# A change to a kernel

A Trainium2 kernel in raw Bass. Each change is traced through the code before it is run; then its result is given, and at the end why.

## The inputs

From the reference program:

~~~python
D_MODEL = 1024
BATCH = 1
SEQ = 512
DEPTH = 2
DEC_BATCH = 8
DEC_SEQ = 8
PAST_LEN = 256
PAGE_SIZE = 128
HEAD_DIM = 64
CONV_K = 4
RMS_EPS = 1e-6
MLP_HIDDEN = 4 * D_MODEL
QUERY_BLOCK = 128
N_AB = (DEPTH + 1) // 2
N_CD = DEPTH // 2
SSM_HEADS = D_MODEL // 64
SSM_HEAD_DIM = 64
SSM_INNER = SSM_HEADS * SSM_HEAD_DIM
SSM_GROUPS = 2
SSM_STATE = 128
SSM_CONV_DIM = SSM_INNER + 2 * SSM_GROUPS * SSM_STATE
SSM_CHUNK = 128
NSA_HEADS = D_MODEL // 64
NSA_KV_HEADS = 2
NSA_REP = NSA_HEADS // NSA_KV_HEADS
NSA_BLOCK = 64
NSA_TOPK = 16
NSA_WINDOW = 512
NSA_CMP_HIDDEN = 256
GDN_HEADS = D_MODEL // 128
GDN_HEAD_DIM = 128
GDN_WIDTH = GDN_HEADS * GDN_HEAD_DIM
GDN_CHUNK = 64
DIL_PATTERNS = ((128, 1), (512, 4), (2048, 16))
DIL_GROUPS = len(DIL_PATTERNS)
DIL_HEADS_PER_GROUP = 8
AB_IN = SSM_INNER + SSM_CONV_DIM + SSM_HEADS + NSA_HEADS * HEAD_DIM + 6 * NSA_KV_HEADS * HEAD_DIM + 3 * NSA_HEADS
AB_MIX = SSM_INNER + NSA_HEADS * HEAD_DIM
NEG = -1e30
~~~

The reference program's inputs, by name, type and shape:

~~~text
x_prompt: float32 [1, 512, 1024]
x_sample: float32 [8, 8, 1024]
cache_ssm_conv: float32 [1, 8, 3, 1536]
state_ssm: float32 [1, 8, 16, 64, 128]
cache_nsa_kv: float32 [1, 20, 128, 4, 2, 64]
cache_nsa_win_kv: float32 [1, 8, 256, 2, 2, 64]
cache_gdn_conv: float32 [1, 8, 3, 3072]
state_gdn: float32 [1, 8, 8, 128, 128]
cache_dil0_kv: float32 [1, 8, 128, 2, 8, 64]
cache_dil1_kv: float32 [1, 8, 256, 2, 8, 64]
cache_dil2_kv: float32 [1, 8, 256, 2, 8, 64]
page_table: int32 [8, 2]
norm_mix_pre: float32 [2, 1024]
norm_mix_post: float32 [2, 1024]
norm_mlp_pre: float32 [2, 1024]
norm_mlp_post: float32 [2, 1024]
mlp_w1: float32 [2, 1024, 4096]
mlp_w2: float32 [2, 4096, 1024]
ab_w_in: float32 [1, 1024, 4416]
ab_w_out: float32 [1, 2048, 1024]
ssm_conv_w: float32 [1, 4, 1536]
ssm_conv_b: float32 [1, 1536]
ssm_dt_bias: float32 [1, 16]
ssm_a_log: float32 [1, 16]
ssm_d: float32 [1, 16]
ssm_norm_w: float32 [1, 1024]
nsa_pe_k: float32 [1, 64, 64]
nsa_pe_v: float32 [1, 64, 64]
nsa_ck_w1: float32 [1, 4096, 256]
nsa_ck_w2: float32 [1, 256, 64]
nsa_cv_w1: float32 [1, 4096, 256]
nsa_cv_w2: float32 [1, 256, 64]
cd_w_in: float32 [1, 1024, 8720]
cd_w_out: float32 [1, 1536, 1024]
gdn_conv_w: float32 [1, 4, 3072]
gdn_dt_bias: float32 [1, 8]
gdn_a_log: float32 [1, 8]
gdn_norm_w: float32 [1, 128]
~~~

## The kernel

This version passes the check below. Parts that the changes do not touch are left out, as marked.

~~~python
from contextlib import ExitStack, contextmanager
import numpy as np
import concourse.bass as bass
from concourse import mybir
F32 = mybir.dt.float32
F32R = mybir.dt.float32r
I32 = mybir.dt.int32
ALU = mybir.AluOpType
ACT = mybir.ActivationFunctionType
AX = mybir.AxisListType
P = 128
D = 1024
# ... lines 13 to 16 left out
NT = SEQ // P
TT = NT + 1
# ... lines 19 to 34 left out
GH = 8
# ... lines 36 to 46 left out
QW = 256
TILES = [(t, P if t < NT else TS) for t in range(TT)]
class Ctx:
    pass
class Chain:
    def __init__(self, eng, sem):
        self.eng, self.sem, self.n = eng, sem, 0
    def __call__(self, ins):
        ins.then_inc(self.sem, 1)
        self.n += 1
        self.eng.wait_ge(self.sem, self.n)
    def mark(self, ins):
        ins.then_inc(self.sem, 1)
        self.n += 1
    def join(self):
        self.eng.wait_ge(self.sem, self.n)
@contextmanager
def stage(nc, *names):
    at = nc.next_id()
    sems = [nc.alloc_semaphore(f"{name}_{at}") for name in names]
    with nc.Block(no_gpsimd_drain=True) as block:
        yield (block, *sems)
    nc.clear_and_free_semaphores(sems)
    nc.all_engine_barrier()
def bc(ap, axis, n):
    u = ap.unsqueeze(axis)
    shape = list(u.shape)
    shape[axis] = n
    return u.to_broadcast(shape)
# ... lines 76 to 82 left out
    K.at = {}
# ... lines 84 to 146 left out
    K.chunks = plan
    K.end, K.split_at, K.split_chunks = [], [], []
    done = 0
    for n, (_, _, units, split, _) in enumerate(plan):
# ... lines 151 to 155 left out
    K.hi_sent = K.lo_sent = 0
# ... lines 157 to 160 left out
    K.high_slot, K.high_free, held = [], [], {}
    for i, n in enumerate(K.split_chunks):
        at = i % (HIGHS + 2) if n in wide else i % HIGHS
# ... lines 164 to 171 left out
    at = K.high_slot[i]
# ... lines 173 to 211 left out
def inv_rms(act, K, ss, n, summed, count, link):
    act.wait_ge(summed, count)
    act.activation(ss, ss, ACT.Ln, scale=1.0 / n, bias=K.eps[0:ss.shape[0], :]).then_inc(link, 1)
    act.wait_ge(link, 1)
    return act.activation(ss, ss, ACT.Exp, scale=-0.5)
def half_of(b):
    return slice(b * HALF, (b + 1) * HALF)
def first_norm(nc, K, HW):
    XS = K.YT[:, 0:KT, :].rearrange("p k n -> p (k n)").rearrange("p (t d) -> p t d", t=TT)
    table = K.table
    with ExitStack() as ctx:
        SQ = ctx.enter_context(nc.sbuf_tensor("fn_sq", [P, 2, TOK], F32))
        SS = ctx.enter_context(nc.sbuf_tensor("fn_ss", [P, TOK], F32))
        RS = ctx.enter_context(nc.sbuf_tensor("fn_rs", [P, TOK], F32))
# ... lines 226 to 331 left out
        rows, n = TILES[at][1], wh.shape[2]
        x = slice(at * P, at * P + rows)
        last = split_products(pe, K.PS[0:rows, 2 * pair, 0:n],
                              [((K.HH[:, k, x], K.HTr[:, k, x]), (wh[:, k, :], wl[:, k, :])) for k in range(KT)])
    return last
def project(nc, K, name, units, masks=None, sync=None):
# ... lines 338 to 341 left out
    first = K.end[units[0][0] - 1]
# ... lines 343 to 384 left out
def initialise(nc, K):
    with ExitStack() as ctx:
        def tmp(name, shape, dt=I32):
            return ctx.enter_context(nc.sbuf_tensor(name, shape, dt))
# ... lines 389 to 455 left out
class SampleMasks:
    def __init__(self, nc, ctx, rows, groups):
        self.rows, self.groups = rows, groups
        self.own, self.own2, self.own3 = (ctx.enter_context(nc.sbuf_tensor(f"i{rows}_own{i}", [P, 15, NS], I32)) for i in range(3))
        self.step = ctx.enter_context(nc.sbuf_tensor(f"i{rows}_row", [P, 1], I32))
        self.drawn, self.link = (ctx.enter_context(nc.semaphore(f"{n}{rows}")) for n in ("own_drawn", "own_link"))
# ... lines 462 to 465 left out
        do = Chain(dve, self.link)
# ... lines 467 to 489 left out
class LevelMasks:
    def __init__(self, nc, ctx):
        self.diff, self.xr, self.fi, self.pi, self.t1, self.t2, self.lo = (
            ctx.enter_context(nc.sbuf_tensor(f"l_{n}", [P, P], I32)) for n in ("diff", "xr", "fi", "pi", "t1", "t2", "lo"))
        self.drawn, self.link = (ctx.enter_context(nc.semaphore(n)) for n in ("level_drawn", "level_link"))
# ... lines 495 to 499 left out
        do = Chain(dve, self.link)
# ... lines 501 to 508 left out
class DilatedMasks:
    def __init__(self, nc, ctx):
        def tmp(name, shape):
            return ctx.enter_context(nc.sbuf_tensor(f"j_{name}", shape, I32))
        self.diff, self.t1, self.t2 = (tmp(n, [P, P]) for n in ("diff", "t1", "t2"))
        self.step, self.half = tmp("step", [P, 1]), tmp("half", [P, 1])
        self.key, self.kd, self.kd2 = (tmp(n, [P, PAST]) for n in ("key", "kd", "kd2"))
        self.hm = tmp("hm", [P, 2])
        self.sample = SampleMasks(nc, ctx, 1, ((0, 1), (1, 4), (2, 16)))
        self.drawn, self.link = (ctx.enter_context(nc.semaphore(n)) for n in ("dil_drawn", "dil_link"))
# ... lines 519 to 527 left out
        do = Chain(dve, self.link)
# ... lines 529 to 559 left out
def load_conv_rows(eng, K, rows, hist_dram, w_dram, b_dram, cols, sem):
    nh = NB * (CONVK - 1)
    for to, at, n in cols:
        eng.dma_start(rows[0:nh, to:to + n], hist_dram[:, :, at:at + n].rearrange("b s c -> (b s) c")).then_inc(sem, 16)
        eng.dma_start(rows[nh:nh + CONVK, to:to + n], w_dram[:, at:at + n]).then_inc(sem, 16)
    if b_dram is not None:
        eng.dma_start(rows[nh + CONVK:nh + CONVK + 1, :], b_dram.unsqueeze(0)).then_inc(sem, 16)
def turn_conv_rows(K, pe, rows, bank, n_ch, n):
    for c in range(n_ch):
        last = pe.transpose(K.PS[:, bank, c * n:(c + 1) * n], rows[0:n, c * P:(c + 1) * P], K.ident[0:n, 0:n])
    return last
def half_projection(K, pe, W, at, pair, b):
    wh, wl = W
# ... lines 573 to 579 stand in the diff
    XW = 2 * (PW + NB * SW)
    XC = work[:, 0:XW].rearrange("p (s n) -> p s n", s=2)
# ... lines 582 to 588 stand in the diff
        @block.sync
        def _(sp):
            fill_ring(K, sp, last_chunk + RING)
        @block.gpsimd
        def _(pool):
            for j in range(2):
                pool.memset(XC[:, j, 0:CONVK - 1], 0.0).then_inc(zeroed, 1)
            pool.memset(SX[:, :, TOK:TP], 0.0).then_inc(zeroed, 1)
            split_low(K, pool, last_chunk + 1)
        @block.tensor
        def _(pe):
            for u in range(n_ch):
                if u % 2 == 0:
                    W = split_wait(K, pe, first + u // 2)
                if u >= pairs:
                    pe.wait_ge(raw_ready, 4 * (u - pairs + 1))
# ... lines 605 to 616 stand in the diff
        @block.scalar
        def _(act):
            for u in range(n_ch):
                if u % 2 == 0:
                    split_high(K, act, first + u // 2 + 1)
                act.wait_ge(K.mm, before + u + 1)
# ... lines 623 to 626 left out
                b = 2 * (u % pairs)
# ... lines 628 to 630 left out
                act.copy(s[:, :, 0:CONVK - 1], HW[:, u, 0:NHIST].rearrange("p (b s) -> p b s", b=NB)).then_inc(raw_ready, 1)
                if 0 <= u - 4 < n_sums:
                    act.wait_ge(summed, u - 3)
                    act.copy(RS[:, u - 4, 0:SEQ], K.PS[:, 6, :])
                    act.copy(RS[:, u - 4, SEQ:TOK], K.PS[:, 7, 0:TS]).then_inc(sum_kept, 1)
                if u >= 1:
                    silu(act, u - 1)
# ... lines 638 to 646 stand in the diff
                dve.wait_ge(raw_ready, 4 * (u + 1))
                s = XC[:, u % 2, PW:].rearrange("p (b s) -> p b s", b=NB)
                dve.tensor_copy(keep[:, u, 0:3], XC[:, u % 2, PW - 3:PW])
                dve.tensor_copy(keep[:, u, 3:27].rearrange("p (b s) -> p b s", b=NB), s[:, :, NS:]).then_inc(kept, 1)
                if u >= 2:
# ... lines 652 to 654 left out
                for i in range(CONVK):
                    w = wT[:, u, i:i + 1]
                    xp, xs = XC[:, u % 2, i:i + SEQ], s[:, :, i:i + NS]
                    if i == 0:
                        if bias:
# ... lines 660 to 665 left out
                    else:
                        dve.wait_ge(tap, n - 1)
                        a = dve.scalar_tensor_tensor(op, xp, w, op, ALU.mult, ALU.add)
                        a.then_inc(tap, 1)
                        dve.wait_ge(tap, n)
# ... lines 671 to 676 stand in the diff
    return last
def store_conv_state(K, sp, rows, out_p, out_s, cols):
    for to, at, n in cols:
        sp.dma_start(out_p[0, :, at:at + n], rows[0:3, to:to + n]).then_inc(K.state_out, 16)
        sp.dma_start(out_s[:, :, at:at + n].rearrange("b s c -> (b s) c"), rows[3:27, to:to + n]).then_inc(K.state_out, 16)
# ... lines 682 to 685 left out
        last = split_products(pe, K.PS[0:n, bank + b, 0:HALF],
                              [((wh[:, k, :], wl[:, k, :]), (K.HH[:, k, half_of(b)], K.HTr[:, k, half_of(b)])) for k in range(KT)])
    return last
def log1p_series(do, dve, x, y, s, q):
    do(dve.tensor_scalar(s, y, 2.0, None, ALU.add))
    do(dve.reciprocal(s, s))
    do(dve.tensor_tensor(s, s, y, ALU.mult))
    do(dve.tensor_tensor(y, s, s, ALU.mult))
    do(dve.memset(q, 2.0 / 17))
    for k in range(7, -1, -1):
        do(dve.tensor_tensor(q, q, y, ALU.mult))
        do(dve.tensor_scalar(q, q, 2.0 / (2 * k + 1), None, ALU.add))
    do(dve.tensor_tensor(q, q, s, ALU.mult))
    do(dve.scalar_tensor_tensor(x, x, 0.0, q, ALU.max, ALU.add))
def ssm(nc, K, HW):
    NCH = SCONV // P
    with ExitStack() as ctx:
        def sb(name, shape):
            return ctx.enter_context(nc.sbuf_tensor(name, shape, F32))
        SX = sb("s_SX", [P, NCH, TP])
        YTF = K.YT[:].rearrange("p k n -> p (k n)")
        Y = YTF[:, KT * TP:].rearrange("p (t d) -> p t d", t=TT)
# ... lines 708 to 712 left out
        sm = [sb(f"s_sm{i}", [P, TT * SH]) for i in range(3)]
        rowp = sb("s_rowp", [P, 3, SH])
        with ExitStack() as c2:
            keep = c2.enter_context(nc.sbuf_tensor("s_keep", [P, NCH, 27], F32))
# ... lines 717 to 720 left out
            with stage(nc, "rows_in", "kept_turned", "kept_out", "padded", "dt_out", "dt_mm", "dve_link", "exp_in", "exp_out",
                       "cum_mm", "cum_out") as (
                    block, rows_in, kept_turned, kept_out, padded, dt_out, dt_mm, dve_link, exp_in, exp_out, cum_mm, cum_out):
                U = TT * SH
# ... lines 725 to 736 left out
                def _(act):
# ... lines 738 to 745 left out
                    act.activation(sm[0][:], sm[0][:], ACT.Exp, scale=-1.0).then_inc(exp_out, 1)
                    split_high(K, act, K.at["dt"] + 1)
                    act.wait_ge(cum_out, 1)
                    act.activation(lf, lf, ACT.Exp).then_inc(exp_out, 1)
                    act.activation(ef, af, ACT.Exp).then_inc(exp_out, 1)
                    act.wait_ge(exp_out, 4)
                @block.tensor
                def _(pe):
                    half_width_products(K, pe, split_wait(K, pe, K.at["dt"]), SH, 0).then_inc(K.mm, 1)
                    turn_kept(K, pe, keep, NCH).then_inc(kept_turned, 1)
                    pe.wait_ge(dt_out, 1)
                    pe.wait_ge(padded, 1)
# ... lines 758 to 760 left out
                    pe.wait_ge(cum_mm, 1)
# ... lines 762 to 767 left out
                def _(dve):
                    do = Chain(dve, dve_link)
# ... lines 770 to 772 left out
                    dve.wait_ge(exp_out, 1)
                    dve.wait_ge(dt_mm, 1)
                    do(dve.tensor_tensor(dt[:], K.PS[:, 2, 0:U].rearrange("p (t h) -> p t h", h=SH),
                                         bc(rowp[:, 1, :], 1, TT), ALU.add))
                    dve.scalar_tensor_tensor(sm[0][:], dtf, -1.0, dtf, ALU.mult, ALU.max).then_inc(exp_in, 1)
                    dve.wait_ge(exp_out, 2)
                    log1p_series(do, dve, dtf, sm[0][:], sm[1][:], sm[2][:])
                    do(dve.tensor_tensor(la[:], dt[:], bc(rowp[:, 0, :], 1, TT), ALU.mult))
                    dve.tensor_scalar(laf, laf, -1.0, None, ALU.mult).then_inc(cum_mm, 1)
                    dve.wait_ge(dt_mm, 2)
                    do(dve.tensor_copy(af, K.PS[:, 3, 0:U]))
# ... lines 784 to 791 stand in the diff
            return ctx.enter_context(nc.sbuf_tensor(name, shape, F32))
        XX = sb("d_xx", [P, 2, D])
        xtok = XX[:, 0, :]
        xd = XX[:, 1, :]
        xdw = sb("d_xdw", [P, D])
        YD = sb("d_YD", [P, D])
        Btok = sb("d_Btok", [P, 256])
        H = sb("d_H", [P, D])
        CTm = sb("d_CTm", [P, 2, NB, TS])
        low = K.YT[:, 0:KT, :].rearrange("p k n -> p (k n)")
        used = SX[:, 0:8, :].rearrange("p c n -> p (c n)")
        h0 = [ap.rearrange("p (q n) -> p q n", n=P) for ap in
              [h0a[:, 0, :], h0a[:, 1, :], low[:, 4096:5120]] + [used[:, b * D:(b + 1) * D] for b in range(NB - 3)]]
        def request_state(ap, b):
            return ap[0, b].rearrange("(q e) p n -> (e p) q n", e=2)
        with ExitStack() as c2:
            UL = low[:, 0:1024].rearrange("p (s h n) -> p s h n", s=2, h=4)
            M = low[:, 1024:5120].rearrange("p (s h n) -> p s h n", s=2, h=SH)
            CB = c2.enter_context(nc.sbuf_tensor("d_CB", [P, 2, P], F32))
            ehl = c2.enter_context(nc.sbuf_tensor("d_ehl", [P, 2, SH], F32))
            with stage(nc, "tr_done", "x_copied", "ul_ready", "yd_ready", "tok_ready", "cb_done", "cb_masked", "r_done", "r_read",
# ... lines 813 to 817 left out
                def decays(hq):
                    return K.PS[:, (7, 4)[hq % 2], :]
# ... lines 820 to 830 left out
                def _(pe):
# ... lines 832 to 853 left out
                    def cumulate(t, hq):
                        n = 4 * t + hq
                        pe.wait_ge(ul_ready, n + 1)
                        if n >= 2:
                            pe.wait_ge(r_read, n - 1)
                        if t >= 2 and hq % 2:
                            pe.wait_ge(h_ready, t - 1)
                        pe.matmul(decays(hq), K.ones[:], UL[:, hq % 2].rearrange("p h n -> p (h n)"),
                                  start=True, stop=True).then_inc(r_done, 1)
# ... lines 863 to 922 left out
                def _(act):
# ... lines 924 to 929 left out
                    def exps(t, hq):
# ... lines 931 to 1007 left out
def ssd_sample(nc, K, Y, la, eacs, xdw, Btok, H, tmp, h0T, CTm, low, h0, request_state):
    HP = SH // 2
    GROUPS = 4
    with ExitStack() as ctx:
# ... lines 1012 to 1016 left out
        with stage(nc, "lax_ready", "bm_ready", "turned", "t_copied", "yoff_done", "cd_mm", "cd_ready", "s_mm", "s_read",
# ... lines 1018 to 1088 left out
            def _(dve):
# ... lines 1090 to 1095 left out
                for n in range(GROUPS * NB // 2):
# ... lines 1097 to 1099 left out
                    if n == GROUPS * NB // 2 - 1:
                        dve.wait_ge(yoff_done, NB)
                        do(dve.tensor_tensor(tmp[0:TS, :].rearrange("p (h q) -> p h q", h=SH),
                                             K.PSF[0:TS, D:2 * D].rearrange("p (h q) -> p h q", h=SH),
                                             bc(eacs[0:TS, NT, :], 2, HD), ALU.mult))
                        dve.tensor_tensor(Y[0:TS, NT, :], Y[0:TS, NT, :], tmp[0:TS, :], ALU.add)
# ... lines 1106 to 1114 left out
            def _(sp):
                sp.wait_ge(h_new, 1)
                sp.dma_start(K.o_ssm_p[0, 0].rearrange("(q e) p n -> (e p) q n", e=2),
                             Hout.rearrange("p (q n) -> p q n", q=HP)).then_inc(K.state_out, 16)
                for i in range(NB // 2):
                    sp.wait_ge(s_read, GROUPS * (i + 1))
# ... lines 1121 to 1139 stand in the diff
            def _(pe):
                for i, (c, t) in enumerate(units):
                    if t == 0:
                        W = split_wait(K, pe, chunk + c)
                    if i >= 4:
                        pe.wait_ge(z_silu, i - 3)
# ... lines 1146 to 1151 stand in the diff
                    n = TILES[t][1]
                    act.wait_ge(K.mm, before + i + 1)
# ... lines 1154 to 1159 stand in the diff
                for i, (c, t) in enumerate(units):
                    n = TILES[t][1]
# ... lines 1162 to 1170 stand in the diff
                block, sq_done, rs_link, rs_done, h_ready, t_done, yt_copied, nw_in):
            @block.scalar
# ... lines 1173 to 1185 stand in the diff
                    if t < TT:
                        dve.tensor_scalar(Y[:, t, :], Y[:, t, :], ss[:, t:t + 1], None, ALU.mult).then_inc(h_ready, 1)
                    if t >= 1:
                        u = t - 1
                        dve.wait_ge(t_done, u + 1)
                        dve.tensor_tensor(K.YT[:, 0:8, u * P:(u + 1) * P],
                                          K.PSF[:, (u % 2) * D:(u % 2) * D + D].rearrange("p (k n) -> p k n", k=KT),
                                          bc(nw[:], 2, P), ALU.mult).then_inc(yt_copied, 1)
            @block.tensor
            def _(pe):
                for t in range(TT):
                    pe.wait_ge(h_ready, t + 1)
                    if t >= 2:
                        pe.wait_ge(yt_copied, t - 1)
                    for k in range(KT):
                        last = pe.transpose(K.PSF[:, (t % 2) * D + k * P:(t % 2) * D + (k + 1) * P],
                                            Y[:, t, k * P:(k + 1) * P], K.ident[:])
                    last.then_inc(t_done, 1)
SCALE = HD ** -0.5
def nsa(nc, K):
    with ExitStack() as ctx:
        def sb(name, shape):
            return ctx.enter_context(nc.sbuf_tensor(name, shape, F32))
# ... lines 1209 to 1229 left out
        units = []
        chunk = K.at["nsa"]
# ... lines 1232 to 1265 left out
        with ExitStack() as c2:
            pe_rows = c2.enter_context(nc.sbuf_tensor("a_pe", [32, 2, P], F32))
            w2 = c2.enter_context(nc.sbuf_tensor("a_w2", [P, 2, 2, HD], F32))
            rows = [c2.enter_context(nc.sbuf_tensor("a_rows", [P, 4096], F32)),
# ... lines 1270 to 1274 left out
def nsa_compress(nc, K, chunk, rows, pe_rows, w2, QT, KV, KTT, KCT, VC, VCZ, PCT, GT):
# ... lines 1276 to 1280 left out
    work = K.HF[:].rearrange("p k n -> p (k n)")
# ... lines 1282 to 1285 left out
    S = work[:, 1024:1536].rearrange("p (t h n) -> p t h n", t=NT, h=NH)
    mx, sm = (work[:, 1536 + 64 * i:1600 + 64 * i].rearrange("p (t h) -> p t h", t=NT) for i in range(2))
    flat = S.rearrange("p t h n -> p (t h) n")
    m2, s2 = mx.rearrange("p t h -> p (t h)"), sm.rearrange("p t h -> p (t h)")
    with stage(nc, "pe_turned", "k_turned", "k_copied", "turned", "t_copied", "hid_silu", "hid_turned", "hid_copied", "out_mm",
# ... lines 1291 to 1306 left out
        def _(pe):
# ... lines 1308 to 1316 left out
            def products(kv, c):
                W = chunk_wait(K, pe, chunk + 4 * kv + c)
                for k in range(8 * c, 8 * c + 8):
                    if k % PER == 0 or k == 8 * c:
                        pe.wait_ge(t_copied, kv * NG + k // PER + 1)
                    last = pe.matmul(K.PS[0:R, 2 + kv, 0:QW], FT[:, kv, k, :], W[:, k - 8 * c, :], start=(k == 0), stop=(k == 31))
                last.then_inc(K.mm, 1)
# ... lines 1324 to 1424 left out
    rows = K.HF[:].rearrange("p k n -> p (k n)")[:, 1024 * b:1024 * (b + 1)] if b < 5 else \
# ... lines 1426 to 1432 left out
def nsa_prompt(nc, K, QT, KV, KTT, VCZ, PCT, GT, VC, GS):
    units = [(m, i, j) for m in range(REP) for i in range(NT) for j in range(2)]
    N = len(units)
    with ExitStack() as ctx:
        def sb(name, shape):
            return ctx.enter_context(nc.sbuf_tensor(name, shape, F32))
# ... lines 1439 to 1442 left out
        sm = sb("p_sm", [P, 3, 2])
        with stage(nc, "s_mm", "nm_ready", "exp_done", "r_ready", "p_even", "p_odd", "turned", "t_act", "t_dve", "pv_done",
# ... lines 1445 to 1526 left out
            def _(act):
# ... lines 1528 to 1533 left out
                for u in range(N):
# ... lines 1535 to 1540 left out
                    for g in range(2):
                        act.wait_ge(nm_ready, 2 * u + g + 1)
                        act.activation(E[:, u % 3, g, 0:L], E[:, u % 3, g, 0:L], ACT.Exp, scale=-1.0,
                                       bias=mx[:, u % 3, g:g + 1], accum_out=sm[:, u % 3, g:g + 1]).then_inc(exp_done, 1)
# ... lines 1545 to 1601 left out
def nsa_sample(nc, K, KV, KTT, KCT, GS):
# ... lines 1603 to 1606 left out
    with ExitStack() as ctx:
        def sb(name, shape):
            return ctx.enter_context(nc.sbuf_tensor(name, shape, F32))
# ... lines 1610 to 1618 left out
        sm = sb("q_sm", [P, NB, 2])
        with stage(nc, "k_turned", "k_copied", "c_mm", "c_ready", "c_exp", "s_mm", "nm_ready", "exp_done", "p_ready",
# ... lines 1621 to 1685 left out
            def _(act):
# ... lines 1687 to 1692 left out
                for b in range(NB):
# ... lines 1694 to 1697 left out
                    for j in range(2):
                        act.wait_ge(nm_ready, 2 * b + j + 1)
                        act.activation(E[:, b % 4, cols[j]], E[:, b % 4, cols[j]], ACT.Exp, scale=-1.0, bias=mx[:, b, j:j + 1],
                                       accum_out=sm[:, b, j:j + 1]).then_inc(exp_done, 1)
# ... lines 1702 to 1760 left out
class Norms:
    def __init__(self, nc, ctx, name, M, post, pre, bank):
        self.M, self.post, self.pre, self.bank = M, post, pre, bank
        (self.sq1, self.ss1, self.ones, self.link, self.rs, self.scaled, self.x_new, self.sq2, self.ss2, self.h,
         self.hh, self.hl) = (ctx.enter_context(nc.semaphore(f"{name}_{s}")) for s in (
             "sq1", "ss1", "ones", "link", "rs", "scaled", "x_new", "sq2", "ss2", "h", "hh", "hl"))
# ... lines 1767 to 1778 left out
    act.activation(rs, rs, ACT.Exp, scale=-0.5).then_inc(C.rs, 1)
# ... lines 1780 to 1787 left out
def chain_x(K, dve, C, b, ks, n=None):
# ... lines 1789 to 1831 left out
def half_product(K, pe, out, wh, wl, c, b, C=None):
# ... lines 1833 to 1855 left out
def layer_tail(nc, K, layer, parts):
# ... lines 1857 to 1860 left out
    before = K.end[mix - 1]
# ... lines 1862 to 1865 left out
    def up_at(r, j):
        first = K.end[up0 + 2 * order.index((True, r)) - 1]
# ... lines 1868 to 1870 left out
    with ExitStack() as ctx:
        def sb(name, shape, dt=F32):
            return ctx.enter_context(nc.sbuf_tensor(f"lt{layer}_{name}", shape, dt))
# ... lines 1874 to 1876 left out
        K.WX = sb("WX", [P, 2, KT * CW], F32R)
        AH, ACC = high_low("AH", [P, NA, TOK])
        SQ1 = sb("SQ1", [P, 2, 2, HALF])
        K.SS1, K.SS2 = sb("SS1", [P, 2, HALF]), sb("SS2", [P, 2, HALF])
        K.SQ2 = sb("SQ2", [P, 4, HALF])
# ... lines 1882 to 1888 left out
        with stage(nc, "a_high", "a_low", "x_back", "relu_done", "sq_done", "high_done", "low_done", "acc_done", "z_out",
# ... lines 1890 to 2170 left out
            def _(dve):
# ... lines 2172 to 2250 left out
                else:
                    for k in range(0, KT, 2):
                        chain_x(K, dve, Z, 1, (k, k + 1), 2)
                    for t, n in TILES:
                        dve.wait_ge(turned, t + 1)
                        o = 2048 + (t % 2) * D + 512
                        dve.tensor_copy(YO[0:n, t, 512:D], K.PSF[0:n, o:o + 512]).then_inc(y_dve, 1)
def gdn_cols(p):
    return [(i * 512, i * GW + p * 512, 512) for i in range(3)]
def gdn(nc, K):
    with ExitStack() as ctx:
        def sb(name, shape):
            return ctx.enter_context(nc.sbuf_tensor(name, shape, F32))
        C = Ctx()
        C.beta, C.gcum, C.dl, C.beg, C.g = (sb(f"g_{n}", [P, TT, GH]) for n in ("beta", "gc", "dl", "beg", "g"))
# ... lines 2266 to 2274 stand in the diff
                cols = gdn_cols(p)
# ... lines 2276 to 2282 stand in the diff
                    S = c3.enter_context(nc.sbuf_tensor(f"k_S{p}", [P, HH, P], F32))
# ... lines 2284 to 2311 stand in the diff
                masks.draw(pool)
                split_low(K, pool, chunk + 1)
            @block.scalar
            def _(act):
                split_high(K, act, chunk)
                act.dma_start(rowp[:, 0, :], K.gdn_a_log[0].partition_broadcast(P)).then_inc(rows_in, 16)
                act.dma_start(rowp[:, 1, :], K.gdn_dt_bias[0].partition_broadcast(P)).then_inc(rows_in, 16)
                act.dma_start(C.nw[:], K.gdn_norm_w[0].unsqueeze(1), allow_slow_non_contiguous=True).then_inc(rows_in, 16)
                act.wait_ge(K.mm, K.end[chunk])
                act.copy(in_halves(BAT[:, 0:TOK]), K.PS[0:2 * GH, 0:2, 0:HALF]).then_inc(ba_out, 1)
                act.wait_ge(ba_turned, 1)
                act.activation(C.beta[:], K.PS[:, 2, 0:2 * U].rearrange("p (t c) -> p t c", t=TT)[:, :, 0:GH],
                               ACT.Sigmoid).then_inc(exp_out, 1)
                act.wait_ge(rows_in, 48)
                act.activation(rowp[:, 0, :], rowp[:, 0, :], ACT.Exp).then_inc(exp_out, 1)
# ... lines 2327 to 2335 stand in the diff
                pe.wait_ge(ba_out, 1)
                pe.wait_ge(padded, 1)
                for t in range(TT):
                    last = pe.transpose(K.PS[:, 2, t * 16:(t + 1) * 16], BAT[:, t * P:(t + 1) * P], K.ident[0:16, 0:16])
                last.then_inc(ba_turned, 1)
                pe.wait_ge(conv_in, 16 * 12)
# ... lines 2342 to 2353 stand in the diff
                do = Chain(dve, dve_link)
                dve.wait_ge(exp_out, 2)
                dve.wait_ge(ba_turned, 1)
# ... lines 2357 to 2374 stand in the diff
    N = RS.shape[1]
    with stage(nc, "logged", "rs_ready", "used", "kept_turned", "kept_out") as (
            block, logged, rs_ready, used, kept_turned, kept_out):
        @block.sync
# ... lines 2379 to 2382 left out
        def _(pe):
            turn_kept(K, pe, keep, 12).then_inc(kept_turned, 1)
        @block.gpsimd
        def _(pool):
            for a, (gates, betas) in enumerate(first):
                g, b = (ap.rearrange("p (t n) -> p t n", n=P) for ap in (gates, betas))
                pool.tensor_tensor(g, K.U5, bc(C.g[:, :, h0 + a], 2, P), ALU.mult)
                pool.tensor_tensor(b, bc(K.ident[:], 1, TT), bc(C.beta[:, :, h0 + a], 2, P), ALU.mult)
        @block.scalar
        def _(act):
            for i in range(0, N, 2):
                act.activation(RS[:, i:i + 2, :], RS[:, i:i + 2, :], ACT.Ln, scale=1.0, bias=K.eps[:]).then_inc(logged, 1)
            for i in range(0, N, 2):
                act.wait_ge(logged, i // 2 + 1)
                act.activation(RS[:, i:i + 2, :], RS[:, i:i + 2, :], ACT.Exp, scale=-0.5).then_inc(rs_ready, 1)
        @block.vector
        def _(dve):
# ... lines 2400 to 2402 left out
            for i in range(N):
                x = SX[:, i, 0:TOK]
                dve.wait_ge(rs_ready, i // 2 + 1)
                dve.scalar_tensor_tensor(x, x, P ** -0.5 if i < n_q else 1.0, RS[:, i, :], ALU.mult, ALU.mult).then_inc(used, 1)
def gdn_norm(nc, K, C, SX, high, N, h0):
    tiles = [SX[:, i, 0:TOK] for i in range(N)]
    ys = [K.YT[:, h0 + i, 0:TOK] for i in range(N)]
    RS = high[:, 0:N * TOK].rearrange("p (s n) -> p s n", s=N)
# ... lines 2411 to 2449 left out
        b.XS, b.AL, b.TM, b.E, b.DT, b.LT, b.QKD, b.TT = tiles
# ... lines 2451 to 2454 left out
        b.S = S[:, heads[a], :]
# ... lines 2456 to 2460 left out
        b.bank = 4 * a
# ... lines 2462 to 2478 left out
    at = [{s: i + 1 for i, s in enumerate(steps)} for steps in (pe_steps, act_steps, dve_steps, pool_steps)]
    PE, AC, DV, PO = at
# ... lines 2481 to 2705 left out
def dilated(nc, K):
    HP = DH // 2
    with ExitStack() as ctx:
        def sb(name, shape):
            return ctx.enter_context(nc.sbuf_tensor(name, shape, F32))
        K.MS = sb("MS", [P, OLD])
        K.HM = sb("HM", [P, 2])
# ... lines 2713 to 2717 left out
        chunk = K.at["dilq"]
# ... lines 2719 to 2736 left out
    units = [(c, t) for c in range(2 * DG) for t in range(TT)]
    before = K.end[chunk - 1]
# ... lines 2739 to 2803 left out
def dilated_prompt_heads(nc, K, q_tiles, KD, V, spare):
    HP = DH // 2
    units = [(hp, i) for hp in range(HP) for i in range(NT)]
    N = len(units)
    work = K.HT[:].rearrange("p k n -> p (k n)")
# ... lines 2809 to 2812 left out
    with ExitStack() as ctx:
        nm = ctx.enter_context(nc.sbuf_tensor("f_nm", [P, 3, 2], F32))
        sm = ctx.enter_context(nc.sbuf_tensor("f_sm", [P, 3, 2], F32))
# ... lines 2816 to 2819 left out
        with stage(nc, "s_near", "s_mm", "nm_ready", "exp_done", "p_ready", "turned", "t_out", "pv_done", "y_out",
# ... lines 2821 to 2885 left out
            def _(act):
                def exponential(u, e):
                    n = len(keys(units[u][1])) * P
                    act.wait_ge(nm_ready, 2 * u + e + 1)
                    act.activation(SE[u % 3][:, e, 0:n], SE[u % 3][:, e, 0:n], ACT.Exp, scale=-1.0, bias=nm[:, u % 3, e:e + 1],
                                   accum_out=sm[:, u % 3, e:e + 1]).then_inc(exp_done, 1)
# ... lines 2892 to 2954 left out
def dilated_sample(nc, K, q_tiles, KD, V, spare):
# ... lines 2956 to 2964 left out
    with ExitStack() as ctx:
        mx = ctx.enter_context(nc.sbuf_tensor("v_mx", [P, 2], F32))
        sm = ctx.enter_context(nc.sbuf_tensor("v_sm", [P, 2], F32))
        with stage(nc, "k_turned", "k_copied", "q_ready", "s_mm", "nm_ready", "exp_done", "p_ready", "turned", "t_copied", "tn_copied",
# ... lines 2969 to 3055 left out
            def _(act):
                for s in range(NB + 1):
# ... lines 3058 to 3070 left out
                    if s < NB:
                        act.wait_ge(nm_ready, s + 1)
                        act.activation(E[:, s % 2, :], E[:, s % 2, :], ACT.Exp, scale=SCALE, bias=mx[:, s % 2:s % 2 + 1],
                                       accum_out=sm[:, s % 2:s % 2 + 1]).then_inc(exp_done, 1)
# ... lines 3075 to 3132 left out
def build(nc, K, upto=99):
    with ExitStack() as ctx:
        def sb(name, shape, dt=F32):
            return ctx.enter_context(nc.sbuf_tensor(name, shape, dt))
        def sem(name):
            return ctx.enter_context(nc.semaphore(name))
        K.n_phys = K.nsa_kv.shape[1]
        K.PS = ctx.enter_context(nc.psum_tensor("PS", [P, 8, 512], F32))
        K.PSF = K.PS[:].rearrange("p b n -> p (b n)")
# ... lines 3142 to 3144 left out
        K.X = sb("X", [P, KT * TP])
        K.XT = K.X[:].rearrange("p (k n) -> p k n", k=KT)
        K.HF, K.HH = sb2("HH", [P, KT, TP])
        K.HT, K.HTr = sb2("HT", [P, KT, TP])
        K.YT, K.YTr = sb2("YT", [P, 16, TP])
        K.WR, K.WRr = sb2("WR", [P, RING, KT * CW])
        K.WH = sb("WH", [P, HIGHS, KT * CW], F32R)
        K.eps = sb("eps", [P, 1])
        K.normT = sb("normT", [P, 8, KT])
        K.ident, K.ones, K.B8, K.CM = (sb(n, [P, P]) for n in ("ident", "ones", "B8", "CM"))
        UN = sb("UN", [P, 2 * TT * P])
        K.U5, K.NM5 = (UN[:, i * TT * P:(i + 1) * TT * P].rearrange("p (t n) -> p t n", t=TT) for i in range(2))
        K.MJ = UN[:]
        K.CV, K.CN = sb("CV", [P, NT, NBLK]), sb("CN", [P, NT, NBLK])
        K.R8, K.SELH = sb("R8", [8, P]), sb("SELH", [P, NH])
        K.SELC, K.SELT = sb("SELC", [P, NB, TS]), sb("SELT", [P, NB])
        K.MO = sb("MO", [P, 3, 15, NS])
        K.w_landed = [sem(f"w_landed{i}") for i in range(RING)]
        K.x_in, K.small_in, K.past_in, K.kept, K.state_out, K.weights_in = (
            sem(n) for n in ("x_in", "small_in", "past_in", "kept", "state_out", "weights_in"))
        K.n_weights_in = 0
        K.mm, K.hi, K.lo = (sem(n) for n in ("mm", "hi", "lo"))
        K.keys_out = [sem(f"keys_out{i}") for i in range(4)]
        K.request_in = sem("request_in")
        K.h0_in = [sem(f"h0_in{i}") for i in range(2)]
        K.rows_in, K.mlp_in, K.gates_in = sem("rows_in"), sem("nsa_mlp_in"), sem("gates_in")
        K.old_keys, K.old_values = ([sem(f"old_{n}{i}") for i in range(3)] for n in ("keys", "values"))
        K.n_state_out, K.n_keys_out = 0, [0] * 4
        K.issued = 0
        plan_chunks(K)
        K.x_mid = nc.dram_tensor("x_mid", (P, KT, TOK), F32).ap()
        K.table = sb("table", [1, NB * PAGES], I32)
        K.table_in = sem("table_in")
        YTF = K.YT[:].rearrange("p k n -> p (k n)")
        K.conv_rows, K.norm_rows = YTF[:, KT * TP:KT * TP + SCONV], YTF[0:8 * KT, KT * TP + SCONV:KT * TP + SCONV + P]
# ... lines 3180 to 3225 left out
    for name, shape in _OUTS:
        o[name] = nc.dram_tensor(f"out_{name}", shape, F32, kind="ExternalOutput").ap()
    K = Ctx()
# ... lines 3229 to 3232 left out
     K.gdn_dt_bias, K.gdn_a_log, K.gdn_norm_w) = (i[n] for n in _INS)
    K.dil = (d0, d1, d2)
# ... lines 3235 to 3237 left out
    K.o_dil_p, K.o_dil_s = (p0, p1, p2), (s0, s1, s2)
    K.past = nc.dram_tensor("past_rows", (NB, PAST, 4 * 2 * HD), F32).ap()
    K.gate_rows = nc.dram_tensor("gate_rows", (TS, 3 * NH), F32).ap()
# ... lines 3241 to 3243 left out
~~~

## The check

Each version is built for the chip and then run in the instruction-level simulator with its race detector on. The run must end, and the outputs must be finite and agree with the reference within bounds. A version can fail by a data race, a semaphore race, a deadlock, NaN or inf, wrong values, a read of memory that it has not written, or a refusal by the build. The simulator fills memory that was never written with NaN and refuses most reads of bytes that still belong to an earlier tile.

## Change 1, to the kernel above

~~~diff
--- before.py
+++ after.py
@@ -573,7 +573,7 @@
     c, x = slice(at * P, (at + 1) * P), half_of(b)
     return split_products(pe, K.PS[:, 2 * pair + b, 0:HALF],
                           [((wh[:, k, c], wl[:, k, c]), (K.HH[:, k, x], K.HTr[:, k, x])) for k in range(KT)])
-def project_conv(nc, K, name, first, n_ch, HW, bias, SX, keep, work, RS=None):
+def project_conv(nc, K, name, first, n_ch, HW, bias, SX, keep, work, RS=None, aside=None):
     NHIST = NB * (CONVK - 1)
     wT = HW[:, :, NHIST:]
     PW, SW = CONVK - 1 + SEQ, CONVK - 1 + NS
@@ -582,7 +582,7 @@
     CO = work[:, XW:XW + 2 * TOK].rearrange("p (s n) -> p s n", s=2)
     before = K.end[first - 1] if first else 0
     last_chunk = first + n_ch // 2 - 1
-    n_sums, pairs = (0, 4) if RS is None else (RS.shape[1], 3)
+    n_sums, pairs = (0, 3 if aside else 4) if RS is None else (RS.shape[1], 3)
     with stage(nc, f"{name}_raw", f"{name}_kept", f"{name}_tap", f"{name}_conv",
                f"{name}_silu", f"{name}_zero", f"{name}_squared", f"{name}_summed", f"{name}_kept_sum") as (
             block, raw_ready, kept, tap, conv_done, silu_done, zeroed, squared, summed, sum_kept):
@@ -605,12 +605,16 @@
                 half_projection(K, pe, W, u % 2, u % pairs, 0)
                 if 0 <= u - 4 < n_sums:
                     i = u - 4
+                    if aside and i == 0:
+                        pe.wait_ge(aside.out, 2)
                     pe.wait_ge(squared, i + 1)
                     if i:
                         pe.wait_ge(sum_kept, i)
                     pe.matmul(K.PS[:, 6, :], K.ones[:], RS[:, i, 0:SEQ], start=True, stop=True)
                     pe.matmul(K.PS[:, 7, 0:TS], K.ones[:], RS[:, i, SEQ:TOK], start=True, stop=True).then_inc(summed, 1)
                 half_projection(K, pe, W, u % 2, u % pairs, 1).then_inc(K.mm, 1)
+                if aside and u == 1:
+                    aside.cumulate(pe)
         def silu(act, u):
             act.wait_ge(conv_done, u + 1)
             act.activation(SX[:, u, 0:TOK], CO[:, u % 2, :], ACT.Silu).then_inc(silu_done, 1)
@@ -638,9 +642,13 @@
                 if 0 <= u - 1 < n_sums:
                     act.wait_ge(silu_done, u)
                     act.activation(RS[:, u - 1, :], SX[:, u - 1, 0:TOK], ACT.Square).then_inc(squared, 1)
+                if aside and u == 4:
+                    aside.decays(act)
             silu(act, n_ch - 1)
         @block.vector
         def _(dve):
+            if aside:
+                aside.series(dve)
             dve.wait_ge(zeroed, 3)
             n = 0
             for u in range(n_ch):
@@ -671,6 +679,10 @@
                         b = dve.scalar_tensor_tensor(os_, xs, w, os_, ALU.mult, ALU.add)
                         b.then_inc(conv_done if i == CONVK - 1 else tap, 1)
                         n += 2 - (i == CONVK - 1)
+                if aside and u == 2:
+                    aside.differences(dve)
+                if aside and u == 4:
+                    aside.products(dve)
 def turn_kept(K, pe, keep, n_ch):
     for c in range(n_ch):
         last = pe.transpose(K.PS[0:27, 5 + c // 4, (c % 4) * P:(c % 4 + 1) * P], keep[:, c, :], K.ident[:])
@@ -784,8 +796,9 @@
                     dve.tensor_tensor(lf, K.PS[:, 4, 0:U], af, ALU.subtract).then_inc(cum_out, 1)
         h0a = sb("d_h0", [P, 2, D])
         ssd_tiles(nc, K, SX, Y, dt, la, dlast, acs, eacs, rowp, h0a)
-        ssm_gate(nc, K, Y, K.at["sz"])
-        ssm_norm(nc, K, Y)
+        sums = sb("n_sums", [P, TT, 4])
+        ssm_gate(nc, K, Y, K.at["sz"], sums)
+        ssm_norm(nc, K, Y, sums)
 def ssd_tiles(nc, K, SX, Y, dt, la, dlast, acs, eacs, rowp, h0a):
     with ExitStack() as ctx:
         def sb(name, shape):
@@ -1121,19 +1134,21 @@
                     for b in (2 * i, 2 * i + 1):
                         sp.dma_start(request_state(K.o_ssm_s, b), h0[b]).then_inc(K.state_out, 16)
                 K.n_state_out += NB + 1
-def ssm_gate(nc, K, Y, chunk):
+def ssm_gate(nc, K, Y, chunk, sums):
     with ExitStack() as ctx:
         SZ = ctx.enter_context(nc.sbuf_tensor("g_SZ", [P, 2, QW], F32))
         masks = SampleMasks(nc, ctx, 3, ((0, 1),))
         units = [(c, t) for c in range(4) for t in range(TT)]
         before = K.end[chunk - 1]
-        with stage(nc, "z_silu", "z_used") as (block, z_silu, z_used):
+        SQ = ctx.enter_context(nc.sbuf_tensor("g_SQ", [P, QW], F32))
+        with stage(nc, "z_silu", "z_used", "zeroed", "squared") as (block, z_silu, z_used, zeroed, squared):
             @block.sync
             def _(sp):
                 fill_ring(K, sp, chunk + 3 + RING)
                 sp.wait_ge(K.state_out, 16 * K.n_state_out)
             @block.gpsimd
             def _(pool):
+                pool.memset(sums[:], 0.0).then_inc(zeroed, 1)
                 masks.draw(pool)
                 split_low(K, pool, chunk + 4)
             @block.tensor
@@ -1146,6 +1161,16 @@
                     proj_matmuls(K, pe, W, "N", t, i % 4).then_inc(K.mm, 1)
             @block.scalar
             def _(act):
+                def square(i):
+                    c, t = units[i]
+                    n = TILES[t][1]
+                    act.wait_ge(z_used, i + 1)
+                    if i == 0:
+                        act.wait_ge(zeroed, 1)
+                    else:
+                        act.wait_ge(squared, i)
+                    act.activation(SQ[0:n, :], Y[0:n, t, c * QW:(c + 1) * QW], ACT.Square,
+                                   accum_out=sums[0:n, t, c:c + 1]).then_inc(squared, 1)
                 for i, (c, t) in enumerate(units):
                     if t == 0:
                         split_high(K, act, chunk + c + 1)
@@ -1154,6 +1179,9 @@
                     if i >= 2:
                         act.wait_ge(z_used, i - 1)
                     act.activation(SZ[0:n, i % 2, :], K.PS[0:n, 2 * (i % 4), 0:QW], ACT.Silu).then_inc(z_silu, 1)
+                    if i:
+                        square(i - 1)
+                square(len(units) - 1)
             @block.vector
             def _(dve):
                 masks.build(K, dve)
@@ -1162,9 +1190,8 @@
                     y = Y[0:n, t, c * QW:(c + 1) * QW]
                     dve.wait_ge(z_silu, i + 1)
                     dve.tensor_tensor(y, y, SZ[0:n, i % 2, :], ALU.mult).then_inc(z_used, 1)
-def ssm_norm(nc, K, Y):
+def ssm_norm(nc, K, Y, sums):
     with ExitStack() as ctx:
-        SQ = ctx.enter_context(nc.sbuf_tensor("n_sq", [P, D], F32))
         ss = ctx.enter_context(nc.sbuf_tensor("n_ss", [P, TT], F32))
         nw = ctx.enter_context(nc.sbuf_tensor("n_w", [P, KT], F32))
         with stage(nc, "sq_done", "rs_link", "rs_done", "h_ready", "t_done", "yt_copied", "nw_in") as (
@@ -1173,13 +1200,10 @@
             def _(act):
                 act.dma_start(nw[:], K.ssm_norm_w[0].rearrange("(k p) -> p k", p=P),
                               allow_slow_non_contiguous=True).then_inc(nw_in, 16)
-                for t in range(TT):
-                    if t:
-                        act.wait_ge(sq_done, t)
-                    act.activation(SQ[:], Y[:, t, :], ACT.Square, accum_out=ss[:, t:t + 1]).then_inc(sq_done, 1)
-                inv_rms(act, K, ss[:], D, sq_done, TT, rs_link).then_inc(rs_done, 1)
+                inv_rms(act, K, ss[:], D, sq_done, 1, rs_link).then_inc(rs_done, 1)
             @block.vector
             def _(dve):
+                dve.tensor_reduce(ss[:], sums[:], AX.X, ALU.add).then_inc(sq_done, 1)
                 dve.wait_ge(rs_done, 1)
                 dve.wait_ge(nw_in, 16)
                 for t in range(TT + 1):
@@ -2266,9 +2290,13 @@
         C.nw = sb("g_nw", [P, 1])
         HW = sb("g_HW", [P, 2, 12, NB * (CONVK - 1) + CONVK])
         rows = K.X[:, 0:1536]
-        gdn_scalars(nc, K, K.at["ba"], C, HW)
         high = K.YT[:, 8:16, :].rearrange("p k n -> p (k n)")
+        U = TT * GH
+        C.sm = [sb(f"h_sm{i}", [P, U]) for i in range(3)]
+        C.rowp, C.eg = sb("h_rowp", [P, 2, GH]), sb("h_eg", [P, U])
+        gdn_scalars(nc, K, K.at["ba"], C, HW, high)
         HH = GH // 2
+        sums = GateSums(nc, ctx, K, C)
         for p in range(2):
             with ExitStack() as c2:
                 SX = c2.enter_context(nc.sbuf_tensor(f"g_SX{p}", [P, 3 * HH, TP], F32))
@@ -2276,7 +2304,7 @@
                 with ExitStack() as c3:
                     keep = c3.enter_context(nc.sbuf_tensor(f"g_keep{p}", [P, 12, 27], F32))
                     RS = c3.enter_context(nc.sbuf_tensor(f"g_RS{p}", [P, 2 * HH, TOK], F32))
-                    project_conv(nc, K, f"gconv{p}", K.at["gconv"] + 6 * p, 12, HW[:, p], False, SX, keep, high, RS)
+                    project_conv(nc, K, f"gconv{p}", K.at["gconv"] + 6 * p, 12, HW[:, p], False, SX, keep, high, RS, sums if p == 0 else None)
                     gdn_l2norm(nc, K, SX, RS, HH, keep, rows, cols, C, gates_and_betas(high), HH * p)
                 with ExitStack() as c3:
                     big = c3.enter_context(nc.sbuf_tensor(f"k_big{p}", [P, 8, TP], F32))
@@ -2284,28 +2312,60 @@
                     for q in range(HH // 2):
                         gdn_pair(nc, K, C, SX, (high[:, 0:8 * TP].rearrange("p (s n) -> p s n", s=8), big[:]), S, q, HH * p)
                 gdn_norm(nc, K, C, SX, high, HH, HH * p)
-def gdn_scalars(nc, K, chunk, C, HW):
+class GateSums:
+    def __init__(self, nc, ctx, K, C):
+        self.K, self.C = K, C
+        self.ready, self.mm, self.out, self.exps, self.link = (
+            ctx.enter_context(nc.semaphore(f"gate_{n}")) for n in ("ready", "mm", "out", "exps", "link"))
+        self.U = TT * GH
+        self.g, self.gcum, self.dl, self.beg, self.beta = (
+            x[:].rearrange("p t h -> p (t h)") for x in (C.g, C.gcum, C.dl, C.beg, C.beta))
+    def series(self, dve):
+        C = self.C
+        do = Chain(dve, self.link)
+        log1p_series(do, dve, self.g, C.sm[0][:], C.sm[1][:], C.sm[2][:])
+        do(dve.tensor_tensor(C.g[:], C.g[:], bc(C.rowp[:, 0, :], 1, TT), ALU.mult))
+        dve.tensor_scalar(self.g, self.g, -1.0, None, ALU.mult).then_inc(self.ready, 1)
+    def cumulate(self, pe):
+        K, C = self.K, self.C
+        pe.wait_ge(self.ready, 1)
+        for t in range(TT):
+            pe.matmul(K.PS[:, 6, t * GH:(t + 1) * GH], K.U5[:, t, :], C.g[:, t, :], start=True, stop=True)
+            last = pe.matmul(K.PS[:, 6, self.U + t * GH:self.U + (t + 1) * GH], K.ones[:] if t < NT else K.B8[:], C.g[:, t, :],
+                             start=True, stop=True)
+        last.then_inc(self.mm, 1)
+    def differences(self, dve):
+        K = self.K
+        dve.wait_ge(self.mm, 1)
+        dve.tensor_copy(self.gcum, K.PS[:, 6, 0:self.U]).then_inc(self.out, 1)
+        dve.wait_ge(self.out, 1)
+        dve.tensor_tensor(self.dl, K.PS[:, 6, self.U:2 * self.U], self.gcum, ALU.subtract).then_inc(self.out, 1)
+    def decays(self, act):
+        act.wait_ge(self.out, 2)
+        act.activation(self.dl, self.dl, ACT.Exp)
+        act.activation(self.C.eg[:], self.gcum, ACT.Exp).then_inc(self.exps, 1)
+    def products(self, dve):
+        dve.wait_ge(self.exps, 1)
+        dve.tensor_tensor(self.beg, self.beta, self.C.eg[:], ALU.mult)
+def gdn_scalars(nc, K, chunk, C, HW, high):
     U = TT * GH
     with ExitStack() as ctx:
         def sb(name, shape):
             return ctx.enter_context(nc.sbuf_tensor(name, shape, F32))
-        sm = [sb(f"h_sm{i}", [P, U]) for i in range(3)]
-        rowp = sb("h_rowp", [P, 2, GH])
-        eg = sb("h_eg", [P, U])
+        sm, rowp = C.sm, C.rowp
         BAT = sb("h_BAT", [2 * GH, TP])
         masks = LevelMasks(nc, ctx)
-        rows = [K.X[:, 1536 * p:1536 * (p + 1)] for p in range(2)]
+        rows = [high[:, 1536 * p:1536 * (p + 1)] for p in range(2)]
         n_rows = NB * (CONVK - 1) + CONVK
-        gf, gcf, dlf, bef, betaf = (x[:].rearrange("p t h -> p (t h)") for x in (C.g, C.gcum, C.dl, C.beg, C.beta))
-        with stage(nc, "rows_in", "conv_in", "conv_turned", "padded", "ba_out", "ba_turned", "exp_in", "exp_out", "g_ready", "cum_mm",
-                   "cum_out", "dve_link") as (block, rows_in, conv_in, conv_turned, padded, ba_out, ba_turned, exp_in, exp_out, g_ready,
-                                              cum_mm, cum_out, dve_link):
+        gf = C.g[:].rearrange("p t h -> p (t h)")
+        with stage(nc, "rows_in", "conv_in", "conv_turned", "padded", "ba_out", "ba_turned", "exp_in", "exp_out", "dve_link") as (
+                block, rows_in, conv_in, conv_turned, padded, ba_out, ba_turned, exp_in, exp_out, dve_link):
             @block.sync
             def _(sp):
+                for p in range(2):
+                    load_conv_rows(sp, K, rows[p], K.gdn_conv[0], K.gdn_conv_w[0], None, gdn_cols(p), conv_in)
                 fill_ring(K, sp, chunk + RING)
                 sp.wait_ge(K.x_in, 48)
-                for p in range(2):
-                    load_conv_rows(sp, K, rows[p], K.gdn_conv[0], K.gdn_conv_w[0], None, gdn_cols(p), conv_in)
             @block.gpsimd
             def _(pool):
                 pool.memset(BAT[:, TOK:TP], 0.0).then_inc(padded, 1)
@@ -2327,9 +2387,6 @@
                 act.wait_ge(exp_in, 1)
                 act.activation(sm[0][:], sm[0][:], ACT.Exp, scale=-1.0).then_inc(exp_out, 1)
                 split_high(K, act, chunk + 1)
-                act.wait_ge(cum_out, 1)
-                act.activation(dlf, dlf, ACT.Exp).then_inc(exp_out, 1)
-                act.activation(eg[:], gcf, ACT.Exp).then_inc(exp_out, 1)
             @block.tensor
             def _(pe):
                 half_width_products(K, pe, split_wait(K, pe, chunk), 2 * GH, 0).then_inc(K.mm, 1)
@@ -2342,12 +2399,6 @@
                 for p in range(2):
                     last = turn_conv_rows(K, pe, rows[p], 5 + p, 12, n_rows)
                 last.then_inc(conv_turned, 1)
-                pe.wait_ge(g_ready, 1)
-                for t in range(TT):
-                    pe.matmul(K.PS[:, 3, t * GH:(t + 1) * GH], K.U5[:, t, :], C.g[:, t, :], start=True, stop=True)
-                    last = pe.matmul(K.PS[:, 4, t * GH:(t + 1) * GH], K.ones[:] if t < NT else K.B8[:], C.g[:, t, :],
-                                     start=True, stop=True)
-                last.then_inc(cum_mm, 1)
             @block.vector
             def _(dve):
                 masks.build(K, dve)
@@ -2357,18 +2408,9 @@
                 do(dve.tensor_tensor(C.g[:], K.PS[:, 2, 0:2 * U].rearrange("p (t c) -> p t c", t=TT)[:, :, GH:],
                                      bc(rowp[:, 1, :], 1, TT), ALU.add))
                 dve.scalar_tensor_tensor(sm[0][:], gf, -1.0, gf, ALU.mult, ALU.max).then_inc(exp_in, 1)
-                dve.wait_ge(exp_out, 3)
-                log1p_series(do, dve, gf, sm[0][:], sm[1][:], sm[2][:])
-                do(dve.tensor_tensor(C.g[:], C.g[:], bc(rowp[:, 0, :], 1, TT), ALU.mult))
-                dve.tensor_scalar(gf, gf, -1.0, None, ALU.mult).then_inc(g_ready, 1)
                 dve.wait_ge(conv_turned, 1)
                 for p in range(2):
                     dve.tensor_copy(HW[:, p].rearrange("p c n -> p (c n)"), K.PS[:, 5 + p, 0:12 * n_rows])
-                dve.wait_ge(cum_mm, 1)
-                do(dve.tensor_copy(gcf, K.PS[:, 3, 0:U]))
-                dve.tensor_tensor(dlf, K.PS[:, 4, 0:U], gcf, ALU.subtract).then_inc(cum_out, 1)
-                dve.wait_ge(exp_out, 5)
-                dve.tensor_tensor(bef, betaf, eg[:], ALU.mult)
 def gates_and_betas(high):
     return [(high[:, (7 - 7 * a) * TP:(8 - 7 * a) * TP], high[:, (5 - 4 * a) * TP:(6 - 4 * a) * TP]) for a in range(2)]
 def gdn_l2norm(nc, K, SX, RS, n_q, keep, rows, cols, C, first, h0):
~~~

### Trace

1. The hunks in order.
   - `project_conv` gains `aside`. With `RS` None, `pairs` stays 4 unless aside is set.
   - The PE loop gains `pe.wait_ge(aside.out, 2)` at u=4 and `aside.cumulate(pe)` after u=1, on bank 6.
   - ACT gains `decays` after u=4. DVE gains `series` before the loop, `differences` after u=2 and `products` after u=4.
   - `ssm` allocates `sums` [P,5,4] and passes it to gate and norm.
   - `ssm_gate` gains `g_SQ`, semaphores `zeroed` and `squared`, a Pool memset and per-unit Square with `accum_out`.
   - `ssm_norm` drops five Squares and `n_sq`, and gains one `tensor_reduce`.
   - `gdn` hoists `sm`, `rowp` and `eg`, moves `high` earlier and creates `GateSums`, used for p=0 only.
   - `gdn_scalars` moves the conv rows from K.X into `high`, ahead of the `x_in` wait, and loses the series, the sums, banks 3 and 4, and `g_ready`, `cum_mm`, `cum_out`.

2. `pairs`: the p=0 call passes both RS (8 sums) and the aside, so n_sums=8, pairs=3, and projections use banks 0 to 5. p=1 passes None as aside. The SSM call leaves aside at its default, so it keeps 4 pairs. Banks 6 and 7 are thus free of projections wherever the aside runs.

3. Does `series` read finished values? It reads C.g (written by DVE `do(...)`), `sm[0]` (ACT Exp with `exp_out` 3) and `rowp[:,0,:]` (ACT Exp). The removed `dve.wait_ge(exp_out, 3)` covered `sm[0]` within the stage. The series now sits in the next stage, behind the end of the Block and `nc.all_engine_barrier()`. Does a Block's end wait for ACT's last instruction? The body is unseen, but `silu(act, n_ch - 1)` writes SX last with nothing waiting inside its stage, and later stages then read SX. The design rests on that ordering. Inside the series, `Chain` puts an increment and a wait on each step: `link` counts 1, 2 and so on, with no other writer. The last `tensor_scalar` increments `ready` to 1.

4. `cumulate`: after u=1's half projection PE waits `ready` >= 1. DVE reaches that before its own `dve.wait_ge(zeroed, 3)`, so it needs nothing from PE. Columns written are t*8 for gcum, 0:40, and 40+t*8, 40:80, with U=40, inside one bank. Every matmul has start=True and stop=True with no accumulation between them, so clearing the bits of the whole bank harms none: as the Trainium skill's PSUM page says, only bits are cleared, not data. K.U5 and K.B8 come from earlier stages. `last.then_inc(self.mm, 1)` suffices, because the Trainium skill's TensorE page says matmuls complete in program order.

5. Bank 6 sharing: `differences` waits `mm` 1, copies 0:40 with `out`=1, waits 1, then subtracts with one PSUM input, `out`=2. Could PE write bank 6 during those reads? PE's next bank 6 write is at u=4, i=0, behind `pe.wait_ge(aside.out, 2)`. Between them, u=2 uses banks 4,5 and u=3 uses 0,1. ACT reads bank 6 only after `summed` 1, which comes later still. The wait stands ahead of both sum matmuls, so no collision arises.

6. Deadlock around these waits, by hand.
   - PE u=0,1: no raw_ready wait; cumulate needs only the series. PE u=2 has none; u=3 needs raw_ready 4, from ACT u=0.
   - PE u=4 needs raw_ready 8 (ACT u=1), then `out` 2, which needs DVE finished with u=2's conv. That needs raw_ready 12 (ACT u=2, K.mm before+3), already issued by PE.
   - Squared 1 comes from ACT u=1 after silu(0), which needs conv_done 1. Present.
   - ACT u=4 needs K.mm before+5 from PE u=4, `summed` 1, and silu(3) with conv_done 4 from DVE u=3. Then `decays` needs `out` 2.
   - DVE u=4 convolves, then waits `exps` 1 from ACT's `decays`. ACT at u=4 needs only conv_done 4 from DVE, not 5, so the cycle does not close.
   - PE u=5 onward and the last trip u=11 (sum i=7) see no new wait.

7. `decays`: dl is exponentiated in place after `out` 2, and DVE touches it no more. `eg` reads gcum and increments `exps`; `products` reads eg and beta. beta was written by ACT's Sigmoid a stage earlier. `beg` and `dl` are first needed in `gdn_pair`, in later stages. `C.g` as the first gates want it (negated) is done before `gdn_l2norm`. No p=1 use repeats a semaphore, so none needs resetting.

8. Conv rows in `high`: the view is 8*640=5120 words; two rows of 1536 end at 3072. The DMAs now start before `sp.wait_ge(K.x_in, 48)`. That wait covers an X transfer, still kept before the stage ends, and K.X is first rewritten in `gdn_l2norm`. Is anything else using YT's upper half then? `layer_tail` precedes it and its text is mostly left out; a still outstanding DMA on YT cannot be excluded from the printed lines. The earlier form overwrote most of the same bytes one stage later, so for those only a transfer outstanding across this stage would matter. PE's reads wait 16*12 = 2 halves × 3 columns × 2 DMAs × 16, exact. `project_conv`'s Pool memsets into `high` come after the barrier. n_rows=28 rows are read and 28 loaded.

9. Remaining DVE work in `gdn_scalars`: `exp_in` goes out before `conv_turned`; the HW copies read banks 5 and 6, and bank 6's next write is in the next stage. ACT ends with `split_high`, waiting on nothing that was removed. No deleted name remains in the printed code: `U`, `sm`, `rowp` and `gf` are all defined. The local `eg`, `gcf`, `dlf` are gone along with their uses.

10. `ssm_gate`: units are 20, c outer. ACT i=1: Silu into SZ[1], then square(0) waits z_used 1 and zeroed 1. Middle i=10: silu needs z_used 9, square(9) needs z_used 10 and squared 9. Last: square(19) needs z_used 20. DVE unit i needs z_silu i+1, issued before square(i) each time, so no cycle; PE's z_silu i-3 likewise advances. SQ is rewritten only after `squared` i. Y columns (c,t) are written once by DVE before they are squared, and DVE's next unit writes another slice.

11. Rows 64:128 of t=4: `sums[0:n, t, c:c+1]` leaves them, but the Pool memset makes them 0, ordered by `zeroed`. ss is then 0, and Ln(0+eps) is finite. The rest of Y was read in full by the earlier Square as well, so the later multiply reads written bytes. All four columns of each t are filled, so the reduce over innermost 4 gives [P,5], matching `ss`. The four quarter sums equal the old 1024-wide sum within rounding.

12. `ssm_norm`: `inv_rms(..., sq_done, 1, ...)` matches the single increment by the reduce. DVE waits `rs_done` 1 before using ss. `tensor_reduce(ss, sums, AX.X, ALU.add)` is all fp32 SBUF, legal on DVE; its argument order cannot be confirmed from the printed lines.

13. Space: gdn holds 3*160+64+160 = 704 more bytes through its halves; the gate adds 1024+80 while norm sheds 4096. The growth is small and the total cannot be formed.

14. Weighing: the removed waits each left with their work, counts match, and no cycle was found. The riskiest new access is PE's sum over bank 6 beside DVE's reads, closed by `pe.wait_ge(aside.out, 2)`. Residual doubt lies in the early row DMAs into YT's upper half and the small space growth. The forecast is that this version passes.

Verdict before the run: it passes the check (chance of passing: 83 in 100).

### Result

The version passed the check.

## Why change 1 passed

A near version failed with a data race:

~~~text
PsumBankConflict: PSUM bank conflict (core 0): PE WRITE(PS) and the earlier DVE READ(PS) both use PSUM bank 6, partitions 0-31, and nothing orders them: the earlier instruction is DVE instruction #1387 and engine PE is only synchronized with DVE instructions through #1365.
Prior Instruction I-15698 : DVE TensorTensor wait:S[gate_out]>=1 out=[dt.float32@g_dl_set:[[40, 128], [1, 40]]] in=[dt.float32@PS_set+3112:[[4096, 128], [1, 40]], dt.float32@g_gc_set:[[40, 128], [1, 40]]] op=AluOpType.subtract  update:S[gate_out]++1
[cut]
~~~

From that version to this one:

~~~diff
--- before.py
+++ after.py
@@ -606,4 +606,6 @@
                 if 0 <= u - 4 < n_sums:
                     i = u - 4
+                    if aside and i == 0:
+                        pe.wait_ge(aside.out, 2)
                     pe.wait_ge(squared, i + 1)
                     if i:
~~~

The place most easily broken is PSUM bank 6 in the p=0 convolution. After u=1, `aside.cumulate(pe)` fills columns 0 to 79 of it. DVE reads them in `differences`, after its u=2 work. At u=4, with i=0, PE writes bank 6 again with the RS sum.

Without the aside wait, that matmul stands behind `pe.wait_ge(squared, i + 1)`, that is `squared` 1. ACT raises it after `silu(act, 0)`, which needs only `conv_done` 1, DVE's u=0. The printed `raw_ready` wait at u=4 asks for 8, which ACT's u=1 gives. Neither covers DVE's work after u=2.

The near version shows this. Its message names a PE write against a DVE subtract that reads `PS_set+3112`, 40 columns into bank 6, and updates `gate_out`. PE was synchronized with DVE through #1365 only, and the read is #1387.

The added `pe.wait_ge(aside.out, 2)` waits for that subtract's completion, and the subtract itself follows the copy through `dve.wait_ge(self.out, 1)`. The wait makes no cycle, since DVE's u=2 needs `raw_ready` 12, from PE and ACT work before PE's u=4.

The rule, that two engines on one bank and quadrant must be ordered, is in the message and in the Trainium skill's PSUM page.

The trace in hindsight. Step 5 decided it: it put both DVE reads ahead of PE's next bank 6 write through `out` 2, and step 6 showed that the wait closes no cycle. Step 3 rested on the unseen body of the Block's end, step 7 on the left-out `gdn_pair`, step 8 on left-out `layer_tail` lines, and step 12 left the `tensor_reduce` argument order open. Step 13 formed no space total. For this build and simulator run the pass settles these doubts: the space fits, the reduce is accepted, and no race was reported on the early row loads into `high`. It does not settle them for the chip.

To carry over. When work is slipped into a pipelined loop on a PSUM bank that the loop uses later, check that the writer's next access waits for the last inserted read by another engine, since the loop's own semaphores may cover only an earlier iteration, and check that the new wait closes no cycle.
